# A change to a kernel

A Trainium2 kernel in raw Bass. Each change is traced through the code before it is run; then its result is given, and at the end why.

## The inputs

From the reference program:

~~~python
D_MODEL = 1024
BATCH = 1
SEQ = 512
DEPTH = 2
GRID_W = 64
CTX_LEN = 256
N_EVEN = (DEPTH + 1) // 2
N_ODD = DEPTH // 2
MLA_HEADS = 8
MLA_Q_RANK = 384
MLA_KV_RANK = 256
MLA_NOPE = 64
MLA_ROPE = 32
MLA_V = 64
MLA_QK = MLA_NOPE + MLA_ROPE
GQA_HEADS = 8
GQA_KV_HEADS = 2
GQA_DIM = 64
EVEN_SPLITS = (MLA_Q_RANK, MLA_KV_RANK, MLA_ROPE, GQA_HEADS * GQA_DIM,
               GQA_KV_HEADS * GQA_DIM, GQA_KV_HEADS * GQA_DIM)
EVEN_IN = sum(EVEN_SPLITS)
EVEN_MIX = MLA_HEADS * MLA_V + GQA_HEADS * GQA_DIM
MLSTM_HEADS = 8
MLSTM_QK = 64
MLSTM_V = 128
MLSTM_CONV = 3
MLSTM_CHUNK = 64
ODD_SPLITS = (2 * MLSTM_HEADS * MLSTM_QK, MLSTM_HEADS * MLSTM_V, MLSTM_HEADS * MLSTM_V, 4 * MLSTM_HEADS)
ODD_IN = sum(ODD_SPLITS)
D_FF = 2816
FFN_CONV = 3
Q_BLOCK = 128
ROPE_THETA = 10000.0
EPS = 1e-6
HEAD_DIM = 64
ATTN_HEADS = 8
KV_HEADS = 2
Q_PER_KV = ATTN_HEADS // KV_HEADS
ATTN_WIDTH = ATTN_HEADS * HEAD_DIM
KV_WIDTH = KV_HEADS * HEAD_DIM
WINDOW = 128
BLOCK = 128
def setup_inputs(seed=0):
    out = dict(first_inputs(seed))
    for name, value in second_inputs(seed + 1).items():
        if name != "x":
            out[name + "_2"] = value
    return out
def setup_inputs(seed=0):
    import zlib
    import numpy as np
    out = dict(_drawn_inputs(seed))
    spreads = {}
    factors = {'norm1_g': 4.199,
     'norm2_g': 2.668,
     'ffn_conv_b': 8.0,
     'mla_qa_g': 8.0,
     'mla_w_qb': 2.957,
     'mla_kva_g': 8.0,
     'mla_q_g': 8.0,
     'mla_k_g': 8.0,
     'gqa_q_g': 8.0,
     'gqa_k_g': 8.0,
     'ml_conv_b': 40.434,
     'ml_out_g': 6.998,
     'b_mod_2': 3.332,
     'g_post_2': 8.046,
     'sink_2': 24.367,
     'conv_b_2': 8.0}
    for name, (base, spread) in spreads.items():
        noise = np.random.default_rng([zlib.crc32(name.encode()), seed]).standard_normal(out[name].shape)
        drawn = base * np.exp(spread * noise) if base else spread * noise
        out[name] = __import__('jax').numpy.asarray(drawn.astype(out[name].dtype))
    for name, factor in factors.items():
        out[name] = (out[name] * factor).astype(out[name].dtype)
    return out
~~~

## The kernel

This version passes the check below. Parts that the changes do not touch are left out, as marked.

~~~python
from contextlib import ExitStack
import numpy as np
import concourse.bass as bass
from concourse import mybir
F32 = mybir.dt.float32
F32R = mybir.dt.float32r
ALU = mybir.AluOpType
AF = mybir.ActivationFunctionType
AX = mybir.AxisListType.X
P = 128
D = 1024
KD = D // P
CTX, LAT = 256, 512
TOK = CTX + LAT
HEADS = 8
FF = 2816
# ... lines 17 to 24 stand in the diff
AHEAD = 3
POOL_LO = (1, 3, 5)
# ... lines 27 to 39 left out
NO_PRODUCT = ("ada", "mod", "modsum")
class Job:
    def __init__(self, kind, src, layer, k, cols, row=0, **more):
        self.kind, self.src, self.layer, self.k, self.cols, self.row = kind, src, layer, k, cols, row
        self.m = sum(c[1] for c in cols)
        self.t0 = more.pop("t0", 0)
        self.t1 = more.pop("t1", TOK)
        self.more = more
# ... lines 48 to 53 stand in the diff
    return [(c, 8), (c + 16, 8), (None, 16), (c + 8, 8), (c + 24, 8), (None, 16)]
def turned_by_pe(j):
    return j.kind == "qk" and j.src == "w_in_2" and j.layer == 1
def stream(jobs):
    return ("jobs", jobs)
# ... lines 59 to 61 left out
def mod_jobs(src, layer, blk, groups, first=0):
    return [Job("mod", src, layer, 2, [(c * 4 * P, 4 * P)], row=q * 2 * P, blk=blk, group=c, q=q)
            for c in range(first, groups) for q in range(4)]
def with_mods(main, extra):
    out, extra, due = [], list(extra), []
    for i, j in enumerate(main):
        out.append(j)
        for d in due:
# ... lines 70 to 76 stand in the diff
            if b.more["q"] == 3:
                due.append([3, Job("modsum", b.src, b.layer, 0, [], blk=b.more["blk"], group=b.more["group"])])
    assert not extra
    return out + [d[1] for d in due]
def mixed(main, extra, per=1, every=1, ahead=False):
    out, extra = [], list(extra)
    for i, j in enumerate(main):
# ... lines 84 to 86 left out
        out.append(j)
        if not ahead and i % every == every - 1:
# ... lines 89 to 96 stand in the diff
        for i in range(a, b):
# ... lines 98 to 108 stand in the diff
    ph.append(("cvec",))
    ph.append(stream(ada_jobs("ada_w", 0, 0, 0, 16)))
    ph.append(("norm", dict(id="a1", t0=0, g="norm1", gl=0, blk=0, shift=0, scale=8)))
    even = [Job("krope", "att_w_in", 0, KD, [(None, 64)] + halves_in_quadrants(640))]
    even += [Job("keep", "att_w_in", 0, KD, [(i * P, P)], dst="CQ", at=i) for i in range(3)]
# ... lines 114 to 116 left out
    base = 672
# ... lines 118 to 123 left out
    even = [Job("qk", "mla_w_qb", 0, 3, [(h * 96, 64)] + halves_in_quadrants(h * 96 + 64), dst="MQ", at=h, g="mq_g", norm="ONES", dim=96,
                rope="M", rhs="hid") for h in range(HEADS)]
    even += [Job("kh", "mla_w_kvb", 0, 2, [(h * P, 64), (None, 64)], at=h, rhs="hid", lo=3) for h in range(HEADS)]
    even += [Job("tokmaj", "mla_w_kvb", 0, 2, [(2 * i * P + 64, 64), ((2 * i + 1) * P + 64, 64)], dst="VM",
                 at=i, width=512, rhs="hid", lo=3) for i in range(4)]
# ... lines 129 to 136 stand in the diff
    odd = [Job("gates", "ml_w_in", 0, KD, [c for d in range(2) for s in range(2)
                                           for c in [(3072 + 16 * d + 8 * r + s + 2 * i, 1) for i in range(4)] + [(None, 28)]],
               which=r) for r in range(2)]
    odd += [Job("mlqk", "ml_w_in", 0, KD, [(i * P, P)], i=i, t0=CTX if i < 4 else 0) for i in range(8)]
    odd += [Job("tokmaj", "ml_w_in", 0, KD, [(D + i * P, P)], dst="MV", at=i, width=D, rhs="h") for i in range(8)]
    odd += [Job("osig", "ml_w_in", 0, KD, [(2 * D + i * P, P)], i=i, t0=CTX) for i in range(8)]
# ... lines 143 to 149 stand in the diff
    for l in range(2):
        t0 = 0 if l == 0 else CTX
        ph.append(("norm", dict(id=f"s{l}", t0=0, g="pre_g", gl=l, blk=2 + l, shift=0, scale=8)))
        s = [Job("qk", "w_in_2", l, KD, halves_apart(j * 64) + halves_apart((j + 4) * 64), dst="SQT", at=j, scale=0.125, rope="G",
# ... lines 154 to 168 left out
        rows = [(h * 64, 64) for j in range(4) for h in (j, j + 4)] + [(768, 256), (512, 256)]
# ... lines 170 to 175 left out
def staged(js):
    out, mains, seen, group = [], [], set(), None
    def emit(stage, j):
        if (stage, j) not in seen:
# ... lines 180 to 182 left out
        if j.kind not in NO_PRODUCT and mains and summed(mains[-1]):
# ... lines 184 to 192 left out
        if j.kind in ("ada", "modsum"):
# ... lines 194 to 206 left out
    late, products = [], [j for j in js if j.kind not in ("mod", "modsum")]
    for stage, j in out:
        late.append((stage, j))
        if stage == 0:
            if j.kind in ("mod", "modsum"):
                continue
            i = products.index(j)
            late += [(3 + d, products[i - 1 - d]) for d in range(2) if i > d and products[i - 1 - d].sq]
    return late + [(3 + d, products[-1 - e]) for e, d in ((0, 0), (1, 1), (0, 1)) if products[-1 - e].sq]
def numbered():
# ... lines 217 to 231 stand in the diff
                    mods += 1
                    continue
                j.n = n
# ... lines 235 to 241 stand in the diff
    return [(0, 0, LAT)] if t0 else [(0, CTX, TOK), (1, 0, CTX)]
def segs(t0):
# ... lines 244 to 250 left out
class Engine:
# ... lines 252 to 255 left out
    def wait_ge(self, sem, value):
        if value > self.seen.get(id(sem), 0):
            self.eng.wait_ge(sem, value)
            self.seen[id(sem)] = value
    def own(self):
        return self.steps.sems[self.name], self.count
    def mark(self, *key):
        self.count += 1
        self.also(*key)
        return self.steps.sems[self.name], 1
    def also(self, *key):
        if key:
            self.steps.at[key] = (self.name, self.count)
def build_program(nc, dram, step):
    phases, jobs = numbered()
# ... lines 271 to 273 left out
    LATE_SPLITS = (13, 14, 15)
    ctx = ExitStack()
    base = 16512
# ... lines 277 to 279 left out
    X = sb("X", [P, KD, TOK], 0)
# ... lines 281 to 287 left out
    T = [sb(f"T{i}", [P, TOK], 173 + 3 * i)[:, :] for i in range(6)]
# ... lines 289 to 309 left out
    CQ = sb("CQ", [P, 3, TOK], 140)
    CKV = sb("CKV", [P, 2, TOK], 149)
# ... lines 312 to 357 left out
    pairs = [ctx.enter_context(nc.psum_tensor(f"pair{i}", [P, D], F32)) for i in range(3)]
# ... lines 359 to 361 left out
    step.sems = {n: sem(n) for n in ("pe_done", "act_done", "dve_done", "pool_done")}
# ... lines 363 to 374 left out
    ringed = [j for j in jobs if j.kind != "mod"]
# ... lines 376 to 387 left out
    def attn_pairs(which):
# ... lines 389 to 407 left out
        else:
            l = int(which[3])
            t0 = 0 if l == 0 else CTX
            for qt in range(t0 // P, 6):
# ... lines 412 to 415 left out
                ks, mask = [], None
# ... lines 417 to 443 left out
        nc.scalar.activation(dst, src, AF.Ln, bias=EPSC[0:n, :], scale=1.0 / dim).then_inc(*act.mark(*(key + ("ln",))))
        act.wait_ge(*act.own())
        nc.scalar.activation(dst, dst, AF.Exp, scale=-0.5).then_inc(*act.mark(*(key)))
# ... lines 447 to 684 left out
    def gate_rows_dve(dve, V, part):
        TT, STT, TS = V.tensor_tensor, V.scalar_tensor_tensor, V.tensor_scalar
# ... lines 687 to 729 left out
    def gate_columns_dve(dve, V, part):
        if part == 0:
            dve.wait_ge(*step("wcols"))
            rows = gate_rows(pairs[2][:, 0:TOK], 6)
# ... lines 734 to 740 left out
    def mlstm_dve(dve, V):
        TT, STT, TS = V.tensor_tensor, V.scalar_tensor_tensor, V.tensor_scalar
        dve.wait_ge(*step("rb"))
        V.tensor_copy(RB, side[1][:, 0:32]).then_inc(*dve.mark("rbread"))
        def weights(i):
# ... lines 746 to 775 left out
        def mix(h):
# ... lines 777 to 794 left out
            for j in range(4):
                hx = HX[:, h, j * P:j * P + P]
                dve.wait_ge(*step("back", h, j))
                STT(hx, out_psum(0, j)[:, 0:P], rec[:, j:j + 1], hx, ALU.mult, ALU.add).then_inc(*dve.mark("mixed", h, j))
# ... lines 799 to 806 left out
        def gate(h):
            dve.wait_ge(*step("mt", h))
            STT(OS[:, h, :], side[1][:, :], par("out_g", h), OS[:, h, :], ALU.mult, ALU.mult).then_inc(*dve.mark("hmul", h))
        def low(h):
            dve.wait_ge(*step("hhi", h))
            dve.wait_ge(*step("mt", h))
            TT(LL[:, h, :], OS[:, h, :], LH[:, h, :].bitcast(F32), ALU.subtract).then_inc(*dve.mark("hmix", h))
# ... lines 814 to 827 left out
    def _(eng):
# ... lines 829 to 831 left out
        mm = nc.tensor.matmul
        state = {"hready": [], "first": False, "columns": False, "low": False, "late": None}
# ... lines 834 to 840 stand in the diff
                key = j.more["blk"], j.more["group"]
                take("side1")
# ... lines 843 to 846 left out
                        ins = mm(side[1][32 * k:32 * k + 32, 0:2 * P], ONES[:, 0:32], ACC[:, key[1] % 2, v, half * 2 * P:half * 2 * P + 2 * P],
                                 start=True, stop=True, tile_position=(0, 32 * k))
# ... lines 849 to 855 stand in the diff
                if j.more["q"] == 0:
                    pe.wait_ge(*step("cvec", 0))
                    take("side1")
                pe.wait_ge(w_loaded[s], 16 * (j.n // NRING + 1))
# ... lines 860 to 866 left out
            if j.pair is None:
# ... lines 868 to 874 stand in the diff
            lo = j.more.get("lo", 0)
            if src == "hid":
                rh, rl = DH, DL
            elif src == "hl":
                rh, rl = LH, LL
            else:
                rh, rl = HH, HL
# ... lines 882 to 888 stand in the diff
                    mm(out[0:j.m, c:e], wh[k], b, start=False, stop=False)
                    ins = mm(out[0:j.m, c:e], wl[k], a, start=False, stop=k == j.k - 1)
            if last:
                ins.then_inc(*pe.mark("mm", j.n))
                free[pr] = [("psum_read", j.n)]
        def pe_wait_rhs(j, src, k, a, b):
            if src == "hid" and j.kind == "addx":
                pe.wait_ge(*step("hid", j.layer, j.more["step"][2], k))
# ... lines 897 to 904 left out
        def sums(sq, ones, n, rows, key, wait):
# ... lines 906 to 911 left out
        def sums_of(s, first, last, key):
            mm(sum_psum(s), ONES, first, start=True, stop=False)
            mm(sum_psum(s), ONES, last, start=False, stop=True).then_inc(*pe.mark(*key))
        def sums_of_columns(s, a, b):
            for k in range(KD):
                pe.wait_ge(*step("nsq", "s1", s, k))
# ... lines 918 to 926 left out
        def norm_sums(q):
            take(2)
            pe.wait_ge(*step("nacc", q["id"], KD - 2))
            for s, a, b in lat_first(q["t0"]):
                pe.wait_ge(*step("nsq", q["id"], s, KD - 1))
                sums_of(s, T[2][:, a:b], T[1][:, a:b], ("nss", q["id"], s))
            free[2] = [("nrstd", q["id"], s, "ln") for s, a, b in lat_first(q["t0"])]
        def part_sums(q, s):
            a, b = (CTX, TOK) if s == 0 else (0, CTX)
            take(2)
            pe.wait_ge(*step("nacc", q["id"], KD - 2, s))
            pe.wait_ge(*step("nsq", q["id"], s, KD - 1))
            sums_of(s, T[2][:, a:b], T[1][:, a:b], ("nss", q["id"], s))
            free[2] = [("nrstd", q["id"], s, "ln")]
        for p in phases:
            if p[0] == "cvec":
                pe.wait_ge(consts_loaded, 16 * 4)
            elif p[0] == "jobs":
                js = p[1]
# ... lines 946 to 950 left out
                for stage, j in staged(js):
# ... lines 952 to 956 left out
                    elif stage == 0 and normed and j is held[1]:
# ... lines 958 to 969 stand in the diff
                        if state["low"] and j.kind != "ada":
# ... lines 971 to 1030 left out
            elif p[0] == "attn":
# ... lines 1032 to 1040 left out
                def scores(p):
# ... lines 1042 to 1048 left out
                    last = [None, None]
# ... lines 1050 to 1175 left out
    def _(eng):
        act = Engine(eng, "act_done", step)
        A = nc.scalar.activation
        nsplit = [0]
        def split():
            if nsplit[0] == len(ringed):
                return
            j = ringed[nsplit[0]]
            nsplit[0] += 1
            if j.kind == "ada":
                return
            act.wait_ge(w_loaded[j.n % NRING], 16 * (j.n // NRING + 1))
            c = j.k * j.m
            act.wait_ge(*act.own())
            nc.scalar.copy(WH[:, j.n % NRING, 0:c], RAW[:, j.n % NRING, 0:c]).then_inc(*act.mark("hi", j.n))
        def epilogue(j, pr):
# ... lines 1192 to 1277 left out
            elif j.kind == "gates":
                act.wait_ge(*step("mm", j.n))
                r = m["which"]
                rows = pairs[pr][:, 0:TOK]
                if r == 0:
                    act.wait_ge(*act.own())
                    A(GR[:, 0, :], rows, AF.Identity, bias=par("gate_i")).then_inc(*act.mark("psum_read", j.n))
                else:
                    act.wait_ge(*act.own())
                    A(GR[:, 1, :], rows, AF.Identity, bias=par("gate_f")).then_inc(*act.mark("psum_read", j.n))
# ... lines 1288 to 1300 left out
            elif j.kind == "yout":
# ... lines 1302 to 1305 left out
                A(T[i % 2][:, 0:n], ps, AF.Square).then_inc(*act.mark("ysq", j.layer, i))
                if i == KD - 1:
                    act.also("psq", j.layer)
# ... lines 1309 to 1320 stand in the diff
                act.wait_ge(*step("nacc", q["id"], k - 2))
            if k < KD - 1:
                if col:
                    act.wait_ge(*step("xcol", col.n))
                A(T[k % 2 if k else 2][:, 0:n], X[:, k, q["t0"]:TOK], AF.Square).then_inc(*act.mark("nsq", q["id"], k))
                return
            for s, a, b in lat_first(q["t0"]):
                if col and not (s and col.t0):
                    act.wait_ge(*step("xcol", col.n, s))
                A(T[1][:, a:b], X[:, k, q["t0"] + a:q["t0"] + b], AF.Square).then_inc(*act.mark("nsq", q["id"], s, k))
        def features_high(q, s, a, b, ks):
            t0 = q["t0"]
            for k in ks:
                t = norm_temp(q, s, k, a, b)
                act.wait_ge(*step("nmul", q["id"], s, k))
                dst = t if k in POOL_LO else HH[:, k, t0 + a:t0 + b]
                A(dst, t, AF.Identity, bias=modv(q["blk"], q["shift"] + k, s)).then_inc(*act.mark())
                if k in POOL_LO:
                    act.wait_ge(*act.own())
                    nc.scalar.copy(HH[:, k, t0 + a:t0 + b], t).then_inc(*act.mark())
                act.also("nhi", q["id"], s, k)
        def turn_halves(j):
# ... lines 1343 to 1345 left out
            if m["dst"] in ("GK", "SK") or m["at"]:
                act.wait_ge(*step("roped", [x.n for x in ringed if x.kind == "qk" and x.n < j.n][-1]))
# ... lines 1348 to 1368 left out
        def squares_of_columns(s, a, b):
            for k in range(KD):
                act.wait_ge(*step("xfin", 0, s, k))
                A(SQC[:, k, :] if s else YB[:, k, a:b], X[:, k, a:b], AF.Square).then_inc(*act.mark("nsq", "s1", s, k))
        def mlsilu(i):
# ... lines 1374 to 1377 left out
            else:
                act.wait_ge(*act.own())
# ... lines 1380 to 1385 stand in the diff
                act.wait_ge(*step("dve_end", pi))
            if p[0] == "cvec":
# ... lines 1388 to 1391 left out
                for _ in range(AHEAD):
                    split()
            elif p[0] == "jobs":
# ... lines 1395 to 1407 stand in the diff
                        if late_context(j) == 3:
                            features_high(LAST_NORM, 1, 0, CTX, range(4, KD))
# ... lines 1410 to 1422 left out
                    if stage == 3:
                        q, k = j.sq
                        if j.kind == "addx":
                            if j.src == "ffn_w_down" and k == 0:
                                act.wait_ge(*step("hidr", j.layer, FT - 1))
# ... lines 1428 to 1550 left out
            elif p[0] == "reload":
                act.wait_ge(*step("xctx_free"))
                act.wait_ge(*step("nmul", "b1", 1, KD - 1))
                act.eng.dma_start(X[:, :, 0:CTX], dram["ctx2"]).then_inc(ctx_reloaded, 16)
    @block.vector
    def _(eng):
        dve = Engine(eng, "dve_done", step)
        V = nc.vector
# ... lines 1559 to 1564 stand in the diff
            j = ringed[nsplit[0]]
            nsplit[0] += 1
            if j.kind == "ada":
                return
            dve.wait_ge(*step("hi", j.n))
            c = j.k * j.m
            dve.wait_ge(*dve.own())
            TT(WL[:, j.n % NRING, 0:c], RAW[:, j.n % NRING, 0:c], WH[:, j.n % NRING, 0:c].bitcast(F32), ALU.subtract).then_inc(*dve.mark("lo", j.n))
# ... lines 1573 to 1578 left out
        def sink_parts():
            c = PARAMS["sink"]
            left = PAR[:, c:c + 2 * HEADS]
            for n in range(2):
                V.tensor_copy(SINKR[:, n, 0:2 * HEADS], left).then_inc(*dve.mark())
                dve.wait_ge(*dve.own())
                TT(SINKF[:, n, 0:2 * HEADS], left, SINKR[:, n, 0:2 * HEADS].bitcast(F32), ALU.subtract).then_inc(*dve.mark())
# ... lines 1586 to 1589 left out
            STT(SINKF[:, 3, 0:2 * HEADS], SINKR[:, 1, 0:2 * HEADS].bitcast(F32), IDENT[:, 1:2], SINKF[:, 2, 0:2 * HEADS], ALU.mult, ALU.add).then_inc(*dve.mark())
            dve.wait_ge(*dve.own())
            V.memset(SINKF[:, 3, 2 * HEADS:2 * HEADS + 2], 0.0).then_inc(*dve.mark())
            STT(SINKR[:, 3, 0:2 * HEADS], SINKF[:, 1, 0:2 * HEADS], IDENT[:, 2:3], SINKF[:, 3, 0:2 * HEADS], ALU.mult, ALU.add).then_inc(*dve.mark())
            dve.wait_ge(*dve.own())
            V.tensor_copy(SINKR[:, 3, 2 * HEADS:2 * HEADS + 2], SINKF[:, 3, 2 * HEADS:2 * HEADS + 2]).then_inc(*dve.mark("sinks"))
        def taps(dst, ps, t0, w0, w2, key):
            for a, b in conv_halves(t0):
                dve.wait_ge(*dve.own())
                STT(dst[:, a + 1:b], ps[:, a:b - 1], w0, dst[:, a + 1:b], ALU.mult, ALU.add).then_inc(*dve.mark())
                dve.wait_ge(*dve.own())
                STT(dst[:, a:b - 1], ps[:, a + 1:b], w2, dst[:, a:b - 1], ALU.mult, ALU.add).then_inc(*dve.mark())
            dve.also(*key)
        def epilogue(j, pr):
# ... lines 1604 to 1628 left out
            elif j.kind == "addx" and "part" in m:
                dve.wait_ge(*step("mm", j.n))
                x = X[:, m["col"], j.t0:j.t1]
                STT(x, pairs[pr][:, 0:j.t1 - j.t0], modv(m["blk"], m["gate"] + m["col"], m["part"]), x, ALU.mult, ALU.add).then_inc(*dve.mark("psum_read", j.n))
            elif j.kind == "addx":
                dve.wait_ge(*step("mm", j.n))
                for s, a, b in lat_first(j.t0):
                    x = X[:, m["col"], j.t0 + a:j.t0 + b]
                    STT(x, pairs[pr][:, a:b], modv(m["blk"], m["gate"] + m["col"], s), x, ALU.mult, ALU.add).then_inc(*dve.mark("xcol", j.n, s))
# ... lines 1638 to 1643 left out
            elif j.kind == "cc":
# ... lines 1645 to 1648 left out
                TT(CV[:, i, 0:n], CV[:, i, 0:n], ps, ALU.mult).then_inc(*dve.mark("psum_read", j.n))
                w = [par("sc_w", (l * 3 + t) * 2 + i) for t in range(3)]
                dve.wait_ge(*dve.own())
                TS(Y[:, i, 0:n], CV[:, i, 0:n], w[1], par("sc_b", l * 2 + i), ALU.mult, ALU.add).then_inc(*dve.mark())
                taps(Y[:, i, :], CV[:, i, :], j.t0, w[0], w[2], ("yconv", l, i))
            elif j.kind == "bc":
                dve.wait_ge(*step("mm", j.n))
                dve.wait_ge(*dve.own())
                TT(Y[:, m["at"], 0:n], Y[:, m["at"], 0:n], ps, ALU.mult).then_inc(*dve.mark("psum_read", j.n))
                dve.also("ymul", j.layer, m["at"])
            elif j.kind == "gc":
                dve.wait_ge(*step("psum_read", j.n))
                dve.wait_ge(*dve.own())
                TT(Y[:, m["at"], 0:n], Y[:, m["at"], 0:n], T[m["at"]][:, 0:n], ALU.mult).then_inc(*dve.mark("ydone", j.layer, m["at"]))
            elif j.kind == "yout":
# ... lines 1664 to 1667 left out
                elif i < KD - 1:
                    dve.wait_ge(*dve.own())
                    TT(T[2][:, 0:n], T[2][:, 0:n], T[i % 2][:, 0:n], ALU.add).then_inc(*dve.mark("pacc", j.layer, i))
        def accumulate(q, k, col):
            n = TOK - q["t0"]
# ... lines 1673 to 1683 stand in the diff
                dve.wait_ge(*dve.own())
                TT(T[2][:, 0:n], T[2][:, 0:n], T[k % 2][:, 0:n], ALU.add).then_inc(*dve.mark("nacc", q["id"], k))
        def add_post(l, k, s, a, b):
# ... lines 1687 to 1690 left out
            TT(x, x, YB[:, k, a:b], ALU.add).then_inc(*dve.mark("xfin", l, s, k))
        def mod_block(j):
# ... lines 1693 to 1704 left out
            for k in range(2):
                for v in range(2):
# ... lines 1707 to 1709 left out
                    else:
                        dve.wait_ge(*step("msum", j.b if k else j.b - 1, 1 - k, v))
                        STT(acc, w, c, acc, ALU.mult, ALU.add).then_inc(*dve.mark("msum", j.b, k, v))
# ... lines 1713 to 1715 left out
        def norm_scales(q):
            dve.wait_ge(*step("mod", q["blk"], q["scale"] + KD - 1))
            g = PAR[:, PARAMS[q["g"]] + q["gl"] * KD:PARAMS[q["g"]] + (q["gl"] + 1) * KD]
            for s in range(2):
# ... lines 1720 to 1725 stand in the diff
                dve.wait_ge(*step("hlo", q["id"], s, k - 4))
            dve.wait_ge(*dve.own())
            STT(t, X[:, k, t0 + a:t0 + b], AB[:, s, k:k + 1], T[3][:, a:b], ALU.mult, ALU.mult).then_inc(*dve.mark("nmul", q["id"], s, k))
        def feature_low(q, s, a, b, k):
            if k in POOL_LO:
                return
            t0, t = q["t0"], norm_temp(q, s, k, a, b)
            dve.wait_ge(*step("nhi", q["id"], s, k))
            STT(HL[:, k, t0 + a:t0 + b], t, modv(q["blk"], q["shift"] + k, s), HH[:, k, t0 + a:t0 + b].bitcast(F32), ALU.add, ALU.subtract).then_inc(*dve.mark("hlo", q["id"], s, k))
        def low_feature(name, k):
            src, g, at = (CQ, "qa_g", 0) if name == "cq" else (CKV, "kva_g", 3)
            dve.wait_ge(*step("lrstd", name))
            dve.wait_ge(*dve.own())
            STT(src[:, k, :], src[:, k, :], par(g, k), low_root[name], ALU.mult, ALU.mult).then_inc(*dve.mark())
            dve.wait_ge(*dve.own())
            V.tensor_copy(DH[:, at + k, :], src[:, k, :]).then_inc(*dve.mark())
            dve.wait_ge(*dve.own())
            TT(DL[:, at + k, :], src[:, k, :], DH[:, at + k, :].bitcast(F32), ALU.subtract).then_inc(*dve.mark("low", at + k))
        def scale_stage(j):
            m = j.more
            if j.kind == "modsum":
# ... lines 1747 to 1750 left out
                for t in range(2):
                    got = pairs[2][:, t * P:t * P + P].rearrange("p (s h x) -> p h s x", s=2, h=2)[:, :, :, 0]
                    to = MOD[:, c:c + 8].rearrange("p (h t s) -> p h t s", h=2, t=2)[:, :, t, :]
                    TT(to, got, PAR[:, b + t:b + t + 3:2].unsqueeze(2).to_broadcast([P, 2, 2]), ALU.add).then_inc(*dve.mark())
# ... lines 1755 to 1757 left out
            if j.kind == "ada":
# ... lines 1759 to 1764 left out
                V.tensor_reduce(to, strips, AX, ALU.add).then_inc(*dve.mark())
# ... lines 1766 to 1784 left out
            elif j.kind == "kh":
# ... lines 1786 to 1790 left out
                TT(MK[64:128, m["at"], :], KR[64:128, :], R[64:128, :], ALU.mult).then_inc(*dve.mark("kready", j.n))
        def rope_stage(j):
# ... lines 1793 to 1797 left out
            if j.kind == "krope" or j.more["rope"] == "M":
                t = (RT_GQ if j.kind == "krope" else RT_MQ)[:, :]
                dve.wait_ge(*dve.own())
                TT(t[64:96, :], x[96:128, :], sin[96:128, :], ALU.mult).then_inc(*dve.mark())
                TT(t[96:128, :], x[64:96, :], sin[64:96, :], ALU.mult).then_inc(*dve.mark())
                dve.wait_ge(*dve.own())
                TT(x[64:128, :], x[64:128, :], cos[64:128, :], ALU.mult).then_inc(*dve.mark())
                dve.wait_ge(*dve.own())
                TT(x[64:128, :], x[64:128, :], t[64:128, :], ALU.add).then_inc(*dve.mark("roped", j.n))
# ... lines 1807 to 1810 left out
            TT(x, x, cos, ALU.mult).then_inc(*dve.mark())
            TT(t, side[0][:, :] if turned_by_pe(j) else t, sin, ALU.mult).then_inc(*dve.mark("rotread", j.n))
            dve.wait_ge(*dve.own())
            TT(x, x, t, ALU.add).then_inc(*dve.mark("roped", j.n))
        dve.wait_ge(consts_loaded, 16 * 4)
        for pi, p in enumerate(phases):
# ... lines 1817 to 1819 left out
            if p[0] == "cvec":
# ... lines 1821 to 1827 left out
                    TS(par(name), par(name), float(dim ** -0.5), None, ALU.mult).then_inc(*dve.mark())
                sink_parts()
# ... lines 1830 to 1840 stand in the diff
                        if summed(j) or j.kind == "tokmaj":
                            side_jobs = [x for x in js[:i] if x.alt == j.alt and (summed(x) or x.kind == "tokmaj")]
                            last = side_jobs[-1] if side_jobs else None
                            step.at[("sqfree", j.n)] = step.at.get(("ss" if summed(last) else "vturn", last.n), ("dve_done", 0)) if last else ("dve_done", 0)
                            step.at[("ssfree", j.n)] = step.at[("sqfree", j.n)]
# ... lines 1846 to 1865 stand in the diff
                            V.tensor_copy(BAND[:, 1:3, :], CONST[:, 5:7, :]).then_inc(*dve.mark())
                            V.tensor_copy(BAND[:, 3, :], ONES).then_inc(*dve.mark("band", f"win{j.layer}"))
# ... lines 1868 to 1870 left out
                        if late_context(j) == 2:
                            dve.wait_ge(*step("nrstd", "s1", 1))
# ... lines 1873 to 1897 left out
                    if stage == 0 and j.kind == "mod":
                        mod_block(j)
                    if stage == 1:
                        scale_stage(j)
# ... lines 1902 to 1908 stand in the diff
                if nxt and nxt[0] == "attn":
                    dve.also("attn_free", nxt[1])
                    dve.also("ready", nxt[1])
            elif p[0] == "norm":
# ... lines 1913 to 1918 left out
                for s, a, b in lat_first(t0)[1 if q["id"] in SPLIT_NORMS else 0:1 if q["id"] == "s1" else 2]:
                    dve.wait_ge(*step("nrstd", q["id"], s))
# ... lines 1921 to 2035 left out
    def _(eng):
        pool = Engine(eng, "pool_done", step)
        for p in phases:
# ... lines 2039 to 2045 left out
            elif p[0] == "attn":
                w = p[1]
                prs = attn_pairs(w)
                if w == "even":
                    last = max(i for i, x in enumerate(prs) if not x["split"])
# ... lines 2051 to 2071 left out
            elif p[0] == "jobs":
                for j in p[1]:
                    if j.kind == "val":
                        i, n, at = j.more["i"], TOK - j.t0, j.more["at"]
                        pool.wait_ge(*step("val", j.layer, i))
# ... lines 2077 to 2082 left out
    def _(eng):
        sp = Engine(eng, "sp", step)
        eng.dma_start(PAR[:], dram["params"]).then_inc(consts_loaded, 16)
        eng.dma_start(CONST[:], dram["consts"]).then_inc(consts_loaded, 16)
        for j in jobs:
            c = j.k * j.m
            src = dram["w"][offs[j]:offs[j] + P * c].rearrange("(p c) -> p c", p=P)
            if j.kind == "mod":
                if j.b == 0:
                    sp.wait_ge(*step("pv", "even", len(attn_pairs("even")) // 2 - 1))
                if j.more["blk"] == 2 and j.more["group"] == 0 and j.more["q"] == 0:
                    sp.wait_ge(*step("hmix", HEADS - 1))
                    sp.wait_ge(*step("mt", HEADS - 1))
                    sp.wait_ge(*step("hhi", HEADS - 1))
                if j.b >= 4:
                    sp.wait_ge(*step("modread", j.b - 4))
# ... lines 2099 to 2105 stand in the diff
                eng.dma_start(X[:], dram["x"]).then_inc(consts_loaded, 16)
        for k in range(KD):
            sp.wait_ge(*step("xfin", 1, 0, k))
            eng.dma_start(dram["out"][k * P:(k + 1) * P, :], X[:, k, CTX:TOK]).then_inc(stored, 16)
        eng.wait_ge(stored, 16 * KD)
    ctx.close()
    step.known = True
def rope_rows(dim, n_freq):
    inv = np.float32(10000.0) ** (-np.arange(n_freq, dtype=np.float32) / np.float32(n_freq))
    t = np.arange(LAT)
    row, col = (t // 64).astype(np.float32), (t % 64).astype(np.float32)
# ... lines 2117 to 2134 left out
    for o, rows, sign in ((64, np.r_[0:8, 16:24], 1.0), (96, np.r_[8:16, 24:32], -1.0)):
# ... lines 2136 to 2150 left out
def lay_out(x):
# ... lines 2152 to 2161 left out
    for name, src in (("norm1", "norm1_g"), ("norm2", "norm2_g"), ("ada_b", "ada_b"), ("mod_b", "b_mod_2"),
                      ("ffn_w", "ffn_conv_w"), ("ffn_b", "ffn_conv_b"), ("qa_g", "mla_qa_g"), ("kva_g", "mla_kva_g"),
                      ("ml_w", "ml_conv_w"), ("ml_b", "ml_conv_b"), ("out_g", "ml_out_g"), ("pre_g", "g_pre_2"),
                      ("post_g", "g_post_2"), ("sc_w", "conv_w_2"), ("sc_b", "conv_b_2")):
        put(name, columns(x[src]))
    for name, src in (("mq_g", "mla_q_g"), ("mk_g", "mla_k_g")):
# ... lines 2168 to 2174 left out
    gate = np.asarray(x["ml_gate_b"]).reshape(4, HEADS)
# ... lines 2176 to 2182 left out
    jobs = numbered()[1]
    parts = []
# ... lines 2185 to 2202 left out
    def tokens(a):
        return np.asarray(a)[0].T.reshape(KD, P, -1).transpose(1, 0, 2)
    both = np.concatenate([tokens(x["ctx"]), tokens(x["x"])], 2)
    return dict(w=w, params=par, consts=consts, rope=rope, x=np.ascontiguousarray(both),
                ctx2=np.ascontiguousarray(tokens(x["ctx_2"])), dft_lat=dft["dft_lat"], dft_ctx=dft["dft_ctx"], dft_w=dw)
def tensors(nc, arrays):
    dram = {n: nc.dram_tensor(f"in_{n}", a.shape, F32, kind="ExternalInput").ap() for n, a in arrays.items()}
    dram["out"] = nc.dram_tensor("out_x", (D, LAT), F32, kind="ExternalOutput").ap()
# ... lines 2211 to 2215 left out
    step = Steps()
# ... lines 2217 to 2221 left out
~~~

## The check

Each version is built for the chip and then run in the instruction-level simulator with its race detector on. The run must end, and the outputs must be finite and agree with the reference within bounds. A version can fail by a data race, a semaphore race, a deadlock, NaN or inf, wrong values, a read of memory that it has not written, or a refusal by the build. The simulator fills memory that was never written with NaN and refuses most reads of bytes that still belong to an earlier tile.

## Change 1, to the kernel above

~~~diff
--- before.py
+++ after.py
@@ -17,8 +17,8 @@
 FT = FF // P
 GROUPS = [(0, 4), (4, 10), (10, 16), (16, 22)]
 SPLIT_NORMS = ("a2", "b1")
-SUMS_AFTER = 0
-FEATURES_AT = {2: (0, 1), 3: (2,), 4: (3, 4), 5: (5,), 6: (6, 7)}
+WHOLE = 4
+FEATURES_AT = {5: (0, 1), 6: (2, 3), 7: (4, 5, 6, 7)}
 EPS = 1e-6
 MASKED = -1e30
 NRING = 4
@@ -48,6 +48,9 @@
         self.n = None
         self.sq = None
         self.pair = None
+        self.weights = more.pop("weights", self)
+        self.last_use = self
+        self.weights.last_use = self
 def halves_apart(c):
     return [(c, 16), (c + 32, 16), (c + 16, 16), (c + 48, 16)]
 def halves_in_quadrants(c):
@@ -70,7 +73,7 @@
             d[0] -= 1
         if due and due[0][0] == 0:
             out.append(due.pop(0)[1])
-        room = j.kind == "val" or (j.kind == "gate" and (j.more["i"] % 2 or j.more["g"] == 0)) or (j.kind == "addx" and "part" not in j.more and (j.more["col"] % 2 or (j.layer == 0 and j.more["step"][2] < 3)))
+        room = j.kind == "val" or (j.kind == "gate" and (j.more["i"] % 2 or j.more["g"] == 0)) or (j.kind == "addx" and not j.more["ends"] and (j.more["col"] % 2 or (j.layer == 0 and j.more["step"][2] < 3)))
         if room and extra:
             b = extra.pop(0)
             out.append(b)
@@ -89,8 +92,10 @@
             out += extra[:per]
             extra = extra[per:]
     return out + extra
-def token_parts():
-    return [dict(part=0, t0=CTX), dict(part=1, t0=0, t1=CTX)]
+def in_parts(product):
+    latent = [product(m, part=0, t0=CTX) for m in range(WHOLE, KD)]
+    return [product(m) for m in range(WHOLE)] + latent + [
+        product(j.more["col"], part=1, t1=CTX, weights=j) for j in latent]
 def ffn_jobs(layer, t0):
     out = []
     for g, (a, b) in enumerate(GROUPS):
@@ -98,11 +103,9 @@
             out.append(Job("gate", "ffn_w_up", layer, KD, [(i * P, P)], t0=t0, i=i, g=g, at=i - a))
             out.append(Job("val", "ffn_w_up", layer, KD, [(FF + i * P, P)], t0=t0, i=i, g=g, at=i - a))
         def down(m, **tokens):
-            out.append(Job("addx", "ffn_w_down", layer, b - a, [(m * P, P)], row=a * P, base=t0, col=m,
-                           blk=layer, gate=40, rhs="hid", step=("down", layer, g, m), **tokens))
-        for part in token_parts() if b == FT and t0 == 0 else [dict(t0=t0)]:
-            for m in range(KD):
-                down(m, **part)
+            return Job("addx", "ffn_w_down", layer, b - a, [(m * P, P)], row=a * P, base=t0, col=m,
+                       blk=layer, gate=40, rhs="hid", ends=b == FT and t0 == 0, step=("down", layer, g, m), **tokens)
+        out += in_parts(down) if b == FT and t0 == 0 else [down(m, t0=t0) for m in range(KD)]
     return out
 def plan():
     ph = []
@@ -129,8 +132,8 @@
     ph.append(stream(mixed(even, ada_jobs("ada_w", 0, 0, 28, 40), 1, ahead=True)))
     ph.append(("attn", "even"))
     rows = [(0, 512)] + [(512 + h * 64, 64) for j in range(4) for h in (j, j + 4)]
-    ph.append(stream([Job("addx", "att_w_out", 0, KD, [(m * P, P)], rows=rows, col=m, blk=0, gate=16, rhs="h",
-                          step=("attout", m), **part) for part in token_parts() for m in range(KD)]))
+    ph.append(stream(in_parts(lambda m, **more: Job("addx", "att_w_out", 0, KD, [(m * P, P)], rows=rows, col=m, blk=0, gate=16,
+                                                    rhs="h", ends=True, step=("attout", m), **more))))
     ph.append(("norm", dict(id="a2", t0=0, g="norm2", gl=0, blk=0, shift=24, scale=32)))
     ph.append(stream(with_mods(ffn_jobs(0, 0), mod_jobs("ada_w", 0, 0, 12, 10) + mod_jobs("ada_w", 1, 1, 12))))
     ph.append(("norm", dict(id="b1", t0=0, g="norm1", gl=1, blk=1, shift=0, scale=8)))
@@ -143,7 +146,7 @@
     ph.append(stream(odd))
     ph.append(("mlstm",))
     ph.append(stream([Job("addx", "ml_w_out", 0, KD, [(m * P, P)], col=m, blk=1, gate=16, rhs="hl", t0=CTX,
-                          step=("mlout", m)) for m in range(KD)]))
+                          ends=True, step=("mlout", m)) for m in range(KD)]))
     ph.append(("norm", dict(id="b2", t0=CTX, g="norm2", gl=1, blk=1, shift=24, scale=32)))
     ph.append(("reload",))
     ph.append(stream(with_mods(ffn_jobs(1, CTX), mod_jobs("w_mod_2", 0, 2, 6) + mod_jobs("w_mod_2", 1, 3, 6))))
@@ -217,15 +220,21 @@
     ph = plan()
     for a, p in zip(ph, ph[1:]):
         if p[0] == "norm" and a[0] == "jobs":
-            parts = 2 if p[1]["id"] in SPLIT_NORMS else 1
-            last = a[1][3:3 + KD] if p[1]["id"] == "a1" else [j for j in a[1] if j.kind not in NO_PRODUCT][-KD * parts:]
+            last = a[1][3:3 + KD] if p[1]["id"] == "a1" else [j for j in a[1] if j.kind not in NO_PRODUCT][-KD:]
+            if p[1]["id"] in SPLIT_NORMS:
+                last = [j for j in a[1] if j.kind == "addx" and j.more["ends"]]
             for k, j in enumerate(last):
-                j.sq = (p[1], k % KD)
+                j.sq = (p[1], j.more["col"] if p[1]["id"] in SPLIT_NORMS else k)
     n = alt = mods = 0
+    shared = 10000
     for p in ph:
         if p[0] == "jobs":
             for j in p[1]:
                 if j.kind == "modsum":
+                    continue
+                if j.weights is not j:
+                    j.n = shared
+                    shared += 1
                     continue
                 if j.kind == "mod":
                     j.b = mods
@@ -235,7 +244,11 @@
                 n += 1
                 j.alt = alt % 2
                 alt += j.kind != "ada"
-    return ph, [j for p in ph if p[0] == "jobs" for j in p[1] if j.kind != "modsum"]
+    return ph, [j for p in ph if p[0] == "jobs" for j in p[1] if j.kind != "modsum" and j.weights is j]
+def second_use(j):
+    return j.weights is not j
+def held_back(j):
+    return j.last_use is not j and j.more["col"] > WHOLE
 def conv_halves(t0):
     return [(0, LAT)] if t0 else [(0, CTX), (CTX, TOK)]
 def lat_first(t0):
@@ -834,7 +847,7 @@
         def take(bank):
             for key in free.pop(bank, []):
                 pe.wait_ge(*step(*key))
-        def job(j, tokens=None, last=True):
+        def job(j, tokens=None, last=True, ks=None):
             if j.kind == "mod":
                 return
             if j.kind == "modsum":
@@ -849,7 +862,7 @@
                 ins.then_inc(*pe.mark("strips", *key))
                 free["side1"] = [("arow",) + key]
                 return
-            s = j.n % NRING
+            s = j.weights.n % NRING
             wh, wl = ([t[:, s, k * j.m:(k + 1) * j.m] for k in range(j.k)] for t in (WH, WL))
             if j.kind == "ada":
                 half, round = j.more["q"] // 2, j.more["q"] % 2
@@ -868,7 +881,7 @@
                 j.pair = uses[0] % 2
                 uses[0] += 1
                 take(j.pair)
-                pe.wait_ge(*step("lo", j.n))
+                pe.wait_ge(*step("lo", j.weights.n))
             pr = j.pair
             out = pairs[pr]
             src = j.more.get("rhs", "h")
@@ -882,7 +895,7 @@
             off = 0 if src == "hl" else j.t0 - j.more.get("base", 0)
             n = j.t1 - j.t0
             for c, e in tokens or [(c, min(n, c + 512)) for c in range(0, n, 512)]:
-                for k in range(j.k):
+                for k in ks or range(j.k):
                     pe_wait_rhs(j, src, k + lo, j.t0 + c, j.t0 + e)
                     a, b = rh[:, lo + k, off + c:off + e], rl[:, lo + k, off + c:off + e]
                     mm(out[0:j.m, c:e], wh[k], a, start=k == 0, stop=False)
@@ -958,12 +971,19 @@
                         job(j, [(512, TOK), (CTX, 512)], last=False)
                         for x in held:
                             job(x, [(0, CTX)])
+                    elif stage == 0 and j.kind == "addx" and j.src == "ffn_w_down" and j.more["col"] < 2:
+                        job(j, ks=range(j.k - 1), last=False)
+                        if j.more["col"] == 0:
+                            first_down = j
+                        else:
+                            for x in (first_down, j):
+                                job(x, ks=[j.k - 1])
                     elif stage == 0:
                         if state["columns"] and j not in held:
                             sums_of_columns(1, 0, CTX)
                             state["columns"] = False
                         job(j)
-                        if j.sq and j.more.get("part") == 1 and j.sq[1] == SUMS_AFTER:
+                        if second_use(j) and j.sq[1] == WHOLE:
                             part_sums(j.sq[0], 0)
                         if j.n == FIRST_SUMS:
                             norm_sums(FIRST_NORM)
@@ -1309,12 +1329,14 @@
                 A(YB[:, i, 0:n], ps, AF.Copy, scale=1.0).then_inc(*act.mark("psum_read", j.n))
         def square(q, k, col=None):
             if q["id"] in SPLIT_NORMS:
-                s = col.more["part"]
-                if k >= 3:
-                    act.wait_ge(*step("nacc", q["id"], k - 2, s))
+                for s in (0, 1) if k < WHOLE else (col.more["part"],):
+                    if k >= 3:
+                        act.wait_ge(*step("nacc", q["id"], k - 2, s))
                 act.wait_ge(*step("xcol", col.n))
                 dst = T[1] if k == KD - 1 else T[k % 2 if k else 2]
-                A(dst[:, col.t0:col.t1], X[:, k, col.t0:col.t1], AF.Square).then_inc(*act.mark("nsq", q["id"], s, k))
+                A(dst[:, col.t0:col.t1], X[:, k, col.t0:col.t1], AF.Square).then_inc(*act.mark())
+                for s in (0, 1) if k < WHOLE else (col.more["part"],):
+                    act.also("nsq", q["id"], s, k)
                 return
             n = TOK - q["t0"]
             if k >= 3:
@@ -1380,6 +1402,7 @@
                 A(LK[:, i - 4, :], T[i % 2], AF.Silu).then_inc(*act.mark("mlsilu", i))
         act.wait_ge(consts_loaded, 16 * 4)
         uses = [0]
+        late_split = False
         for pi, p in enumerate(phases):
             act.also("act_end", pi)
             if p[0] in ("norm", "lownorm", "attn", "mlstm", "post") and (p[0] != "norm" or p[1]["id"] not in ("s1",) + SPLIT_NORMS):
@@ -1395,13 +1418,19 @@
                 js = p[1]
                 for stage, j in staged(js):
                     if stage == 0 and j.kind != "mod":
-                        if j.kind != "modsum" and j.n not in LATE_SPLITS:
+                        if j.kind != "modsum" and j.n not in LATE_SPLITS and not second_use(j) and not held_back(j):
                             split()
-                        if j.sq and j.more.get("part") == 1:
+                        if j.kind not in NO_PRODUCT and late_split:
+                            split()
+                            late_split = False
+                        if second_use(j):
                             q, k = j.sq
-                            if k == SUMS_AFTER + 1:
+                            if k == WHOLE + 1:
                                 norm_root(q, 0, CTX, TOK)
                             features_high(q, 0, CTX, TOK, FEATURES_AT.get(k, ()))
+                            if k in (WHOLE + 1, KD - 1):
+                                split()
+                                late_split = True
                         if late_context(j) == 2:
                             norm_root(LAST_NORM, 1, 0, CTX)
                             features_high(LAST_NORM, 1, 0, CTX, range(0, 4))
@@ -1559,6 +1588,7 @@
         TT, STT, TS = V.tensor_tensor, V.scalar_tensor_tensor, V.tensor_scalar
         nsplit = [0]
         uses = [0]
+        late_split = False
         def split():
             if nsplit[0] == len(ringed):
                 return
@@ -1673,11 +1703,14 @@
             if k == KD - 1:
                 return
             if q["id"] in SPLIT_NORMS:
-                s, c = col.more["part"], slice(col.t0, col.t1)
-                dve.wait_ge(*step("nsq", q["id"], s, k))
+                parts, c = (0, 1) if k < WHOLE else (col.more["part"],), slice(col.t0, col.t1)
+                for s in parts:
+                    dve.wait_ge(*step("nsq", q["id"], s, k))
                 if k:
                     dve.wait_ge(*dve.own())
-                    TT(T[2][:, c], T[2][:, c], T[k % 2][:, c], ALU.add).then_inc(*dve.mark("nacc", q["id"], k, s))
+                    TT(T[2][:, c], T[2][:, c], T[k % 2][:, c], ALU.add).then_inc(*dve.mark())
+                    for s in parts:
+                        dve.also("nacc", q["id"], k, s)
                 return
             dve.wait_ge(*step("nsq", q["id"], k))
             if k:
@@ -1720,6 +1753,10 @@
                 c = modcol(q["blk"]) + 2 * q["scale"] + s
                 dve.wait_ge(*dve.own())
                 STT(AB[:, s, :], MOD[:, c:c + 2 * KD - 1:2], 1.0, g, ALU.add, ALU.mult).then_inc(*dve.mark())
+        def norm_feature(q, k):
+            feature(q, 0, CTX, TOK, k)
+            if k >= 2:
+                feature_low(q, 0, CTX, TOK, k - 2)
         def feature(q, s, a, b, k):
             t0, t = q["t0"], norm_temp(q, s, k, a, b)
             if k - 4 in POOL_LO:
@@ -1830,11 +1867,16 @@
                 dve.also("xready", "a1")
             elif p[0] == "jobs":
                 js = p[1]
+                products = [j for j in js if j.kind not in NO_PRODUCT]
+                summed_early = []
                 for stage, j in staged(js):
                     if stage == 0 and j.kind not in ("mod", "modsum"):
                         i = js.index(j)
-                        if j.n not in LATE_SPLITS[:-1]:
+                        if j.n not in LATE_SPLITS[:-1] and not second_use(j) and not held_back(j):
                             split()
+                        if j.kind not in NO_PRODUCT and late_split:
+                            split()
+                            late_split = False
                         if j.n == LATE_SPLITS[-1] + 1:
                             split()
                         j.pair_dve = uses[0] % 2
@@ -1846,20 +1888,28 @@
                             side_jobs = [x for x in side_jobs if summed(x)]
                             last = side_jobs[-1] if side_jobs else None
                             step.at[("rfree", j.n)] = step.at.get(("kready" if last.kind == "kh" else "scaled", last.n), ("dve_done", 0)) if last else ("dve_done", 0)
-                        if j.sq and j.more.get("part") == 1:
-                            if j.sq[1] == 0:
-                                norm_scales(j.sq[0])
-                            for k in FEATURES_AT.get(j.sq[1], ()):
-                                if k == 0:
-                                    dve.wait_ge(*step("nrstd", j.sq[0]["id"], 0))
-                                feature(j.sq[0], 0, CTX, TOK, k)
-                                if k >= 2:
-                                    feature_low(j.sq[0], 0, CTX, TOK, k - 2)
-                            if j.sq[1] == KD - 1:
-                                feature_low(j.sq[0], 0, CTX, TOK, KD - 2)
-                                feature_low(j.sq[0], 0, CTX, TOK, KD - 1)
+                        if second_use(j):
+                            q, k = j.sq
+                            if k == WHOLE + 1:
+                                dve.wait_ge(*step("nrstd", q["id"], 0))
+                            for f in FEATURES_AT.get(k, ())[0:2]:
+                                norm_feature(q, f)
                         epilogue(j, uses[0] % 2)
                         uses[0] += j.kind != "ada"
+                        if j.sq and j.more.get("part") == 0 and j.sq[1] == KD - 1:
+                            norm_scales(j.sq[0])
+                            before = products[products.index(j) - 1]
+                            accumulate(*before.sq, before)
+                            summed_early.append(before)
+                        if second_use(j):
+                            if k in (WHOLE + 1, KD - 1):
+                                split()
+                                late_split = True
+                            for f in FEATURES_AT.get(k, ())[2:]:
+                                norm_feature(q, f)
+                            if k == KD - 1:
+                                feature_low(q, 0, CTX, TOK, KD - 2)
+                                feature_low(q, 0, CTX, TOK, KD - 1)
                         if j.kind == "silu" and (j.more["dst"], j.more["at"]) == ("GA", 3):
                             dve.wait_ge(*step("hlo", f"s{j.layer}", 1, POOL_LO[-1]))
                             V.tensor_copy(BAND[:, 0, :], IDENT).then_inc(*dve.mark())
@@ -1902,7 +1952,8 @@
                     if stage == 2:
                         rope_stage(j)
                     if stage == 4:
-                        accumulate(*j.sq, j)
+                        if j not in summed_early:
+                            accumulate(*j.sq, j)
                 nxt = phases[pi + 1] if pi + 1 < len(phases) else None
                 if nxt and nxt[0] == "norm":
                     dve.also("xready", nxt[1]["id"])
@@ -2099,7 +2150,7 @@
                 eng.dma_start(MODW[:, j.b % 4].rearrange("p k c -> p (k c)"), src).then_inc(mod_loaded[j.b % 4], 16)
                 continue
             if j.n >= NRING:
-                sp.wait_ge(*step("mm", j.n - NRING))
+                sp.wait_ge(*step("mm", ringed[j.n - NRING].last_use.n))
             eng.dma_start(RAW[:, j.n % NRING, 0:c], src).then_inc(w_loaded[j.n % NRING], 16)
             if j.n == 1:
                 eng.dma_start(TR[:], dram["rope"]).then_inc(consts_loaded, 16)
~~~

### Trace

1. Inventory of the diff.
   - Constants: `SUMS_AFTER` gives way to `WHOLE = 4`, and `FEATURES_AT` moves to columns 5, 6, 7.
   - `Job`: `weights` and `last_use` are added.
   - `in_parts`: columns 0..3 over all tokens, 4..7 over latent tokens, then 4..7 again over context tokens with shared weights.
   - `numbered`: second uses get n from 10000 and leave `ringed`. `sq` now follows the column.
   - PE: slot `j.weights.n % NRING`, wait on `lo` of the weights, and a `ks` argument. Down columns 0 and 1 are split at the last k.
   - ACT and DVE: squares and sums cover both parts for whole columns. `split()` calls are skipped for held-back columns and second uses, and `late_split` calls are added.
   - DVE: `norm_feature` and `summed_early`.
   - SP: a ring slot is reloaded after `last_use`.

2. Job list. `in_parts` yields twelve products. Call the weighted ones L0..L7, at consecutive ring positions, and the second uses S4..S7. S4 reads the slot of L4, and so on. `numbered` gives S4..S7 numbers 10000 and up, so `mm` keys stay distinct. The next ringed job is L8, the first gate of the following stream. The four slots hold L4..L7 until S4..S7 have run.

3. Slot reuse on SP: `sp.wait_ge(*step("mm", ringed[j.n - NRING].last_use.n))`. L8 waits for `mm` of S4, L9 for S5, L10 for S6 and L11 for S7. L12 waits for L8. Since `ringed` is indexed by n without gaps, the lookup is right, and held weights are not overwritten early.

4. PE operands. `lo` of the weights was marked by the time of the first use, and SP reloads a slot only after `last_use`, so S4..S7 read WH and WL that are still in place. For context tokens `out[0:j.m, c:e]` with n = 256 is one chunk. `ks` with `start=k == 0` leaves one start per chunk, and `stop` falls in the second call. For down columns 0 and 1 the two jobs sit in different pairs, `uses[0] % 2`, so neither start clears the other's bank. This closes.

5. Squares. A whole column (k < 4) waits on both `nacc` parts and publishes both `nsq` keys on one count. Column 0 writes T[2], and columns 1..3 alternate T[1] and T[0] over all tokens. Latent columns 4..6 and their context twins use disjoint column ranges. `accumulate` publishes `nacc` for the same parts. The early accumulate names the product before L7, which is L6, and the later stage 4 skips it. Keys and producers agree.

6. How far ahead do the splits run? `AHEAD = 3` on ACT gives splits of 0, 1 and 2, and each ringed job then calls `split()` once at its stage 0, so job r splits r+3. The `LATE_SPLITS` catch-up is partly in left-out lines, so call the lead a on entry to the first block and test what it must be. L4 is not held back (`j.more["col"] > WHOLE` is 4 > 4, false), so it splits L(4+a). L5, L6 and L7 are held back and split nothing.

7. Bounds on a.
   - If a is 2 on ACT or DVE, L4 reaches only L6. The PE's `pe.wait_ge(*step("lo", j.weights.n))` for L7 then waits for a split that is called only at S5, while DVE stands in the epilogue of L7 waiting for its product. That is a cycle.
   - If a is 4, L4 calls the split of L8. Its load waits for S4, which the PE reaches only after L5..L7.
   - So the block is served only by a = 3, which is also what `AHEAD` suggests.

8. Count the first block with a = 3. L4 splits L7. S4 splits nothing. S5 (k = 5) splits L8 and sets `late_split`. S6 splits L9 at its start and clears the flag. S7 (k = 7) splits L10 and sets the flag again. At L8 the ordinary `split()` takes L11, and then `if j.kind not in NO_PRODUCT and late_split` takes L12. Three calls were skipped and four added, so the lead after L8 is 4. The printed ACT and DVE loops have the same count.

9. Does anything bring the lead back to 3? The streams in between call `split()` once per ringed product in the printed condition. Second uses and held-back jobs occur only in these two blocks, and mods are not in `ringed`. `LATE_SPLITS` is 13..15, long past. A left-out extra call could only raise the lead. So the lead is at least 4 when the second block, the last group of `ffn_w_down` in layer 0, begins, unless an earlier wait already stops it. A lead of 4 alone is not always fatal: job r then asks for r+4, whose load waits for `mm` of r itself, and `lo` of r is done.

10. The second block, M0..M7 with twins N4..N7. At stage 0 of M4 both engines call `split()` for M8.
    - ACT: `act.wait_ge(w_loaded[...])` for M8. SP loads M8 only after `mm` of M4's `last_use`, which is N4.
    - DVE: `dve.wait_ge(*step("hi", j.n))` for M8, before `epilogue(M4)`.
    - PE: M4 and M5 may run if their pairs are free. M6 takes the pair of M4, whose `free[pr]` is `("psum_read", M4)`, and that key is marked by DVE in `epilogue(M4)`.

    Could the PE get to N4 another way? Its stream is in order: M6 precedes N4, and M6 is stopped at `take`. So ACT waits for SP, SP for N4, the PE for DVE, and DVE for ACT. The cycle holds on every schedule.

11. Down columns 0 and 1 in the same stream. `mm` of column 0 is now marked only after column 1's first part. With the lead at 4, the split at column 0 waits for that mark, which needs `hid` of the last k. Part of its producer is left out, so whether it stops there is open. It would be the same kind of failure, only sooner.

12. DVE names. In the second-use branch `q, k = j.sq` is set before `k` is used after the epilogue, under the same `second_use(j)` test. `norm_scales` after L7 precedes the first `feature` at S5, which also waits for `nrstd` of part 0. The PE emits those sums after S4 (`j.sq[1] == WHOLE`). ACT takes the root at S5 before any split that waits on later work. No fault was found in these.

13. Weighing. Buffers, keys and PSUM banks close. The split count does not: each block adds one split too many, and a block tolerates a lead of exactly 3. The first block can run only with 3, and then the second meets 4 and stops. Any other entry value stops the first block. No value is written wrongly before that on the printed lines, so the forecast is a hang over the weight ring, at latest at column 4 of layer 0's last down projection.

Verdict before the run: it deadlocks (chance of passing: 8 in 100).

### Result

The version deadlocked.

~~~text
DeadlockException: Deadlock detected!
simulate(): machine quiescent with 45 timeline(s) still parked — deadlock:
  core 0 I-14758: parked on SemWait { wait: SyncWait { sync_type: semaphore, id: 102, ant_name: Some("dve_done"), wait_mode: sem_ge_imm, wait_value: Some(596), wait_reg: None }, receive_overhead_ns: 8 }
  core 0 I-18437: parked on SemWait { wait: SyncWait { sync_type: semaphore, id: 101, ant_name: Some("act_done"), wait_mode: sem_ge_imm, wait_value: Some(481), wait_reg: None }, receive_overhead_ns: 11 }
  core 0 I-22418: parked on SemWait { wait: SyncWait { sync_type: semaphore, id: 101, ant_name: Some("act_done"), wait_mode: sem_ge_imm, wait_value: Some(488), wait_reg: None }, receive_overhead_ns: 35 }
  core 0 I-22904: parked on SemWait { wait: SyncWait { sync_type: semaphore, id: 100, ant_name: Some("pe_done"), wait_mode: sem_ge_imm, wait_value: Some(439), wait_reg: None }, receive_overhead_ns: 0 }
  core 0 I-3084: parked on SemWait { wait: SyncWait { sync_type: semaphore, id: 102, ant_name: Some("dve_done"), wait_mode: sem_ge_imm, wait_value: Some(597), wait_reg: None }, receive_overhead_ns: 29 }
[cut]
~~~

## Trying a fix

The cut message names no engines; counted from the code, its waits fit the first block. At S7, DVE runs `split()` before features 6 and 7: it waits for `hi` of L10, likely act_done 481. ACT stands in `features_high(4..7)`, waiting for `nmul` 6, dve_done 596; its split comes afterwards. The PE's 597 fits `hlo` 4, Pool's 488 the context `nhi` 1, SP's 439 `mm` of L8. The added DVE `split()` ahead of the `[2:]` loop sets this off. A repair can give both engines one order; moving DVE's call last leaves the features early. Steps 8 to 10 also hold: four added splits for three skipped hang block two. `late_split` after S7 must therefore stay false on both engines.

~~~diff
--- before.py
+++ after.py
@@ -1431,5 +1431,5 @@
                             if k in (WHOLE + 1, KD - 1):
                                 split()
-                                late_split = True
+                                late_split = k == WHOLE + 1
                         if late_context(j) == 2:
                             norm_root(LAST_NORM, 1, 0, CTX)
@@ -1903,7 +1903,4 @@
                             summed_early.append(before)
                         if second_use(j):
-                            if k in (WHOLE + 1, KD - 1):
-                                split()
-                                late_split = True
                             for f in FEATURES_AT.get(k, ())[2:]:
                                 norm_feature(q, f)
@@ -1911,4 +1908,7 @@
                                 feature_low(q, 0, CTX, TOK, KD - 2)
                                 feature_low(q, 0, CTX, TOK, KD - 1)
+                            if k in (WHOLE + 1, KD - 1):
+                                split()
+                                late_split = k == WHOLE + 1
                         if j.kind == "silu" and (j.more["dst"], j.more["at"]) == ("GA", 3):
                             dve.wait_ge(*step("hlo", f"s{j.layer}", 1, POOL_LO[-1]))
~~~

DVE now issues `nmul` 6 and 7 before it asks for `hi` of L10, so ACT can finish its features and split. S5, S6 and S7 add three splits for the three skipped, and L8 takes only L11, so the lead stays 3 into the second block. The remaining risk is the deferred `mm` of down column 0 and the left-out `norm_temp` and `hid` producers, where a hidden race or wait could show. Chance of passing: 80 in 100.

The patched version passed the check.

The run confirms that the two edits together end the hang (simulator only, not run on a chip). Neither edit was run alone, so the surplus split is shown only by the count. The patch cures the cycle, giving up DVE's split of L10 ahead of features 6 and 7. ACT's `split()` could instead go between features 5 and 6. "must therefore stay false" is false: by the count, setting `late_split` only after S7 also gives three added splits. The PE and Pool readings rest partly on left-out lines.

## Why change 1 failed

The rule comes from the code: each engine's program stands at its wait, so two engines must not each have a wait ahead of the increment that the other is waiting for. In these two blocks, before the change, both engines called `split()` at the start of a product, ahead of any feature. The second rule is that the added splits of the first block equal its skipped ones, because the second block must be entered with a lead of 3. The Trainium skill lists an unsatisfiable set of semaphore waits as a cause of hangs, so a chip would hang too (not run).

The trace in hindsight. The outcome was reached by a wrong cause. Steps 8 to 10 decided the forecast: four splits added against three skipped. That surplus is real in the printed lines and the patched version does not have it, but its hang in the second block was not run, because the first block stops at its last product.

Step 12, "No fault was found in these", overlooked the fault: ACT waits for `nmul` 6 before the split that DVE needs before making it. Step 13's "and then the second meets 4 and stops" is false: the first block stops at column 7 with a lead of 3 as well. Step 7's bounds rule out leads of 2 and 4, but they do not show that 3 serves the block. Step 13's "a hang over the weight ring" is the wrong place too: the cycle's two waits are on `nmul` and `hi`, and neither is on the reload of a slot. Step 8, "S7 (k = 7) splits L10", is never reached on ACT. Step 5, "A whole column (k < 4) waits on both `nacc` parts", holds only for k = 3.

The entry lead in steps 6 and 7 rested on left-out lines. Step 11's doubt about a lead of 4 stays open, since the patched version keeps the lead at 3.

To carry over. When two engines' programs interleave the same split and feature steps, write both orders side by side for each column and check that the two engines never each wait ahead of the increment that the other is waiting for. Where a later block depends on the lead, count added against skipped calls as well.
